# A change to a kernel

A Trainium2 kernel in raw Bass. Each change is traced through the code before it is run; then its result is given, and at the end why.

## The inputs

From the reference program:

~~~python
D_MODEL = 1024
BATCH = 1
SEQ = 512
DEPTH = 2
DEC_BATCH = 8
DEC_SEQ = 4
PAST_LEN = 512
PAGE_SIZE = 128
N_A_LAYERS = DEPTH // 2
N_B_LAYERS = DEPTH - N_A_LAYERS
D_FF = -(-8 * D_MODEL // (3 * 256)) * 256
CHUNK = 128
D_A = 2 * D_MODEL
A_GROUPS = 8
HEAD_DIM = 64
N_HEADS = D_MODEL // HEAD_DIM
N_KV_HEADS = 4
Q_PER_KV = N_HEADS // N_KV_HEADS
ROPE_DIM = HEAD_DIM // 4
ROPE_THETA = 500000.0
CMP_STRIDE = 16
CMP_LEN = 2 * CMP_STRIDE
SEL_BLOCK = 64
SEL_TOPK = 16
WINDOW = 512
Q_BLOCK = 128
N_BRANCH = 3
EPS = 1e-6
ATTN_SCALE = HEAD_DIM ** -0.5
kernel_name = 'yoco_gmlp_nsa_decode_step'
~~~

The reference program's inputs, by name, type and shape:

~~~text
x_prompt: float32 [1, 512, 1024]
x_sample: float32 [8, 4, 1024]
cache_kv_cmp: float32 [40, 128, 2, 4, 64]
cache_kv_slc: float32 [40, 128, 2, 4, 64]
state_kv_win: float32 [8, 512, 2, 4, 64]
page_table: int32 [8, 4]
norm_mix: float32 [2, 1024]
norm_ffn: float32 [2, 1024]
ffn_w_gate: float32 [2, 1024, 2816]
ffn_w_up: float32 [2, 1024, 2816]
ffn_w_down: float32 [2, 2816, 1024]
a_w_in: float32 [1, 1024, 4096]
a_ln_g: float32 [1, 2048]
a_ln_b: float32 [1, 2048]
a_w_spatial: float32 [1, 8, 128, 128]
a_b_spatial: float32 [1, 8, 128]
a_w_out: float32 [1, 2048, 1024]
kv_norm: float32 [1024]
kv_w: float32 [1024, 1536]
k_norm_cmp: float32 [64]
k_norm_slc: float32 [64]
k_norm_win: float32 [64]
cmp_pos_k: float32 [32, 64]
cmp_pos_v: float32 [32, 64]
cmp_w_k: float32 [32, 64, 64]
cmp_w_v: float32 [32, 64, 64]
b_w_in: float32 [1, 1024, 1072]
b_q_norm: float32 [1, 64]
b_w_out: float32 [1, 1024, 1024]
~~~

## The kernel

This version passes the check below. Parts that the changes do not touch are left out, as marked.

~~~python
import numpy as np
from contextlib import ExitStack
import concourse.bass as bass
from concourse import mybir
F32 = mybir.dt.float32
F32R = mybir.dt.float32r
I32 = mybir.dt.int32
ALU = mybir.AluOpType
ACT = mybir.ActivationFunctionType
AX = mybir.AxisListType
P = 128
D = 1024
KT = D // P
TP, NB, TS = 512, 8, 4
TD = NB * TS
T = TP + TD
HALF = T // 2
TT = TP // P + 1
PAD = TT * P - T
FF = 2816
DA = 2048
GA = 8
NH, NG, R, HD = 16, 4, 4, 64
NBR = 3
PAST, PAGE = 512, 128
PAGES = PAST // PAGE
NPOOL = 40
SUB, NCMP = 16, 31
NSEQ = 1 + NB
EPS = 1e-6
SCALE = HD ** -0.5
NEG = -1e30
FLOOR = -1e29
CW = 256
QT = TP // P
TILE_B = T * 4
ACTB = KT * TILE_B + PAD * 4
A_BASE = 1152
A_RAW = A_BASE
A_WH = A_RAW + 2 * KT * CW * 4
A_WL = A_WH + 2 * KT * CW * 4
A_HT = A_WL + 2 * KT * CW * 4
A_P0 = A_HT + KT * TILE_B
A_P1 = A_P0 + 2 * ACTB
A_P2 = A_P1 + 2 * ACTB
A_V = A_P2 + 2 * KT * TILE_B
A_SG = A_V + TT * DA * 4
A_C = A_SG + 2 * TILE_B
C_ID, C_ONE, C_KEPT = 0, 128, 256
C_TRIL, C_BD, C_REP, C_EARLY = 0, 128, 160, 192
C_BONE, C_CAUS, C_CMP = 0, 128, 256
# ... lines 52 to 54 left out
C_SEL = C_ROPE + TT * 16
C_HM = C_SEL + (NB // 2) * P
C_LATE = C_HM + NH
# ... lines 58 to 60 left out
    late = np.zeros((P, C_LATE), np.float32)
# ... lines 62 to 72 left out
    for qt in range(QT):
# ... lines 74 to 77 left out
    row = np.arange(P)
# ... lines 79 to 94 left out
        self.eng, self.sem, self.n, self.turn = eng, sem, 0, 0
    def put(self, ins):
        ins.then_inc(self.sem, 1)
        self.n += 1
    def settle(self):
        self.eng.wait_ge(self.sem, self.turn + self.n)
# ... lines 101 to 104 left out
        self.turn, self.at = i * per, self.n + per
# ... lines 106 to 112 left out
        self.unit = 0
# ... lines 114 to 116 left out
        at = (self.item, self.unit, self.use, self.up)
# ... lines 118 to 122 left out
def build_program(nc, x_prompt, x_sample, cache_kv_cmp, cache_kv_slc, state_kv_win, page_table,
# ... lines 124 to 131 left out
    def at(name, addr, shape, dt=F32):
        return nc.alloc_sbuf_tensor_at(name, shape, dt, offset=addr)
    def sem(name):
        return ctx.enter_context(nc.semaphore(name))
# ... lines 136 to 148 left out
    small = at("small", A_C + 1504, [P, 2, 16])
# ... lines 150 to 152 left out
    C_MS, C_RS, C_NIL = 48, 56, 64
    A_X = A_C + 1824
# ... lines 155 to 157 left out
    late = at("late", A_X, [P, C_LATE])
    hgain = at("hgain", A_X + C_LATE * 4, [P, 3, HD])
    gates = at("gates", A_X + C_LATE * 4 + 768, [P, TT, 3 * NH])
# ... lines 161 to 168 left out
    kvtok = at("kvtok", A_P2, [P, TT, NBR * 512])
    qTn = at("qTn", A_P2 + 30720, [P, KT, T])
    qTr = at("qTr", A_P2 + 30720 + KT * TILE_B, [P, KT, T])
    KTb = at("KTb", A_P2 + 30720 + 2 * KT * TILE_B, [P, 2, 2, PAST])
    knT = at("knT", A_P2 + 38912 + 2 * KT * TILE_B, [P, 2, 2, TD])
    assert A_P2 + 38912 + 2 * KT * TILE_B + 512 <= A_SG
    qtok = at("qtok", A_P0, [P, TT, D])
    gw = at("gw", A_P0 + 20480, [P, KT, 3 * NH])
    ksqt = at("ksqt", A_P0 + 22528, [P, TT, 512])
    qsqt = [at(f"qsqt{j}", A_V + 13312 + 5120 * j, [P, TT, CW]) for j in range(2)]
    gwh = at("gwh", A_V + 24576, [P, KT, 3 * NH], F32R)
    gwl = at("gwl", A_V + 26112, [P, KT, 3 * NH], F32R)
    gT = at("gT", A_V + 27648, [3 * NH, T])
    rt = at("rt", A_P0 + 32768, [P, 4, TT * NG * 8])
    assert 32768 + 16 * TT * NG * 8 <= 2 * ACTB
    W2 = at("W2", A_WH, [P, 2, SUB, HD])
    posr = at("posr", A_SG, [SUB, 2, P])
    posT = at("posT", A_SG + 1024, [P, 2, SUB])
    cbuf = [at(f"cbuf{j}", A_WH + 8192 + 8192 * j, [P, PAGES, 512]) for j in range(2)]
    T2 = at("T2", A_P1, [P, 2, NG, PAST])
    vc = at("vc", A_P0 + 20480, [NCMP, NSEQ, 256])
    kcr = at("kcr", A_P0 + 29696, [P, NSEQ, 2, NCMP])
    vcr = at("vcr", A_P1 + 16384, [P, NSEQ, 2, NCMP])
# ... lines 192 to 206 stand in the diff
    KTd = [KTb, at("KTd1", A_P2, [P, 2, 2, PAST])]
    gtmp = at("gtmp", A_SG + 2048, [P, NB // 2, NH, 3])
    PS = ctx.enter_context(nc.psum_tensor("PS", [P, 8, 512], F32))
    ident = cst[:, C_ID:C_ID + P]
    ones = cst[:, C_ONE:C_ONE + P]
# ... lines 212 to 229 left out
    s_out = sem("outputs_stored")
    tok_done = sem("token_major_stored")
    gate_mm, gate_done = sem("gate_products"), sem("gates_done")
    gw_hi, gw_lo, gate_st, gate_tr = sem("gate_weights_high"), sem("gate_weights_split"), sem("gates_stored"), sem("gates_turned")
    k_sq, k_ms, k_sd, k_done = sem("head_squares"), sem("head_means"), sem("head_deviations"), sem("heads_ready")
    t_done, t_evd, t_eva = sem("qk_transposed"), sem("qk_stored_dve"), sem("qk_stored_act")
    c_load = [sem("cmp_cache0"), sem("cmp_cache1")]
    c_tr, c_lo, c_up, c_mm, c_st = sem("cmp_transposed"), sem("cmp_lower"), sem("cmp_upper"), sem("cmp_products"), sem("cmp_stored")
# ... lines 238 to 244 stand in the diff
    kv_load = [sem(f"sample_cache{j}") for j in range(6)]
    d_tr, d_kd, d_ka = sem("sample_keys_transposed"), sem("sample_keys_dve"), sem("sample_keys_act")
    d_s, d_mx, d_ex, d_p = sem("sample_scores"), sem("sample_maxima"), sem("sample_exp"), sem("sample_probs")
    d_pt, d_ptd, d_pta, d_o, d_oe, d_ot, d_oh = (
# ... lines 249 to 263 left out
    at_ffn = [take_ffn()]
    at_kv = plan.take(6, 6)
    at_q = plan.take(4, 4)
    at_wo = plan.take(4, 4)
# ... lines 268 to 276 stand in the diff
    def pair_of(c):
        return (act1, act2)[c % 2]
    def psum_u(ps, mt):
        return PS[:, 4 * ps + 2 * mt:4 * ps + 2 * mt + 2, 0:HALF]
    def cols(x, c, n=1):
        return x[:, bass.ds(c, n), :] if not isinstance(c, int) else x[:, c:c + n, :]
    block = ctx.enter_context(nc.Block())
    @block.sync
    def _(sp):
# ... lines 286 to 294 left out
        def segment(at, w, turns, c0=0, r0=0, kn=KT, w_b=None):
            item = at[0]
            with sp.Fori(0, turns) as i:
                for s in range(2):
                    if w_b is None:
                        c = sp.snap(c0 + (2 * i + s) * CW)
                        src = block_of(w, r0, kn, c)
                    else:
                        c = sp.snap(c0 + i * CW)
                        src = block_of((w, w_b)[s], r0, kn, c)
# ... lines 305 to 315 left out
        sp.dma_start(xtok[0:TD, QT, :], x_sample.rearrange("b t d -> (b t) d")).then_inc(s_x[QT], 16)
        segment(at_v, a_w_in[0], 4, c0=DA)
        for j, g in enumerate((a_ln_g, a_ln_b)):
            sp.dma_start(ln_gb[:, j, :], g.to_broadcast([P, DA])).then_inc(s_ln, 16)
# ... lines 320 to 328 left out
        sp.dma_start(a_v_sample[0].rearrange("b t d -> (b t) d"), vt[0:TD, QT, :]).then_inc(s_out, 16)
# ... lines 330 to 332 left out
        sp.dma_start(late[:, :], c_late).then_inc(s_late, 16)
        for j, g in enumerate((b_q_norm[0], k_norm_slc, k_norm_win)):
            sp.dma_start(hgain[:, j, :], g.rearrange("(o d) -> o d", o=1).to_broadcast([P, HD])).then_inc(s_late, 16)
        for g2 in range(2):
            sp.dma_start(knc[64 * g2:64 * g2 + 64, :], k_norm_cmp.rearrange("(d o) -> d o", o=1)).then_inc(s_late, 16)
# ... lines 338 to 341 left out
        sp.dma_start(gw[:, :, :], b_w_in[0][:, D:D + 3 * NH].rearrange("(k p) n -> p k n", p=P)).then_inc(s_gw, 16)
# ... lines 343 to 346 left out
        for dst, dst_s, br in ((kv_cmp_prompt, kv_cmp_sample, 0), (kv_slc_prompt, kv_slc_sample, 1),
                               (kv_win_prompt, None, 2)):
            sp.dma_start(dst[0].rearrange("(t p) a g d -> p t (a g d)", p=P),
                         kvtok[:, 0:QT, 512 * br:512 * br + 512]).then_inc(s_out, 16)
            if dst_s is not None:
                sp.dma_start(dst_s.rearrange("b t a g d -> (b t) (a g d)"),
                             kvtok[0:TD, QT, 512 * br:512 * br + 512]).then_inc(s_out, 16)
        for b in range(NB):
            sp.dma_start(kv_win_sample[b, PAST - TS:PAST].rearrange("t a g d -> t (a g d)"),
                         kvtok[TS * b:TS * b + TS, QT, 1024:1536]).then_inc(s_out, 16)
        sp.wait_ge(halves, 2 * (at_q[1] + 4))
        for j, w in enumerate((cmp_w_k, cmp_w_v)):
# ... lines 359 to 361 left out
        def pages(dst, src, b, sem_):
            for pg in range(PAGES):
                v = sp.value_load(ptab[0:1, b * PAGES + pg:b * PAGES + pg + 1], min_val=0, max_val=NPOOL - 1)
                row = src.rearrange("n s a g d -> (n s) (a g d)")[bass.ds(v * PAGE, PAGE), :]
                sp.dma_start(dst[:, pg, :], row).then_inc(sem_, 16)
        sp.wait_ge(s_ptab, 16)
        for b in range(NB):
            if b >= 2:
                sp.wait_ge(c_tr, 4 * b)
            pages(cbuf[b % 2], cache_kv_cmp, b, c_load[b % 2])
        def sample(b):
            j = b % len(slots)
            pages(slots[j][:, 0], cache_kv_slc, b, kv_load[j])
            sp.dma_start(slots[j][:, 1],
                         state_kv_win[b].rearrange("(g p) a h d -> p g (a h d)", p=PAGE)).then_inc(kv_load[j], 16)
        sp.wait_ge(c_mm, 2 * NSEQ)
# ... lines 378 to 384 stand in the diff
        sp.wait_ge(d_o, 1)
        for b in range(6, NB):
            sample(b)
        sp.wait_ge(d_o, 2)
        with sp.Fori(0, 2) as i:
            for s in range(2):
# ... lines 391 to 393 left out
                v = b_w_out[0][:, bass.ds(c, CW)].rearrange("(p g r d) n -> p g d r n", p=2, g=2, r=R)
                for g2 in range(2):
                    for p in range(2):
                        sp.dma_start(raw[64 * g2:64 * g2 + 64, s, R * p:R * p + R, :], v[p, g2]).then_inc(loaded[s], 16)
        ffn(1)
        for t in range(TT):
            m = P if t < QT else TD
            sp.wait_ge(y_evd, t + 1)
            sp.wait_ge(y_eva, t + 1)
            dst = y_prompt[0, t * P:(t + 1) * P, :] if t < QT else y_sample.rearrange("b t d -> (b t) d")
            sp.dma_start(dst, ytok[t % 2][0:m, :]).then_inc(y_st[t % 2], 16)
        sp.wait_ge(y_st[0], 48)
        sp.wait_ge(y_st[1], 32)
        sp.wait_ge(s_out, OUTS)
    @block.tensor
    def _(pe):
        def item_a(rs, ps, n, use, X, kn=KT, fresh=None):
            xh, xl = X
            def products(mt, k):
                for W, Xp, last in ((wh, xh, False), (wh, xl, False), (wl, xh, True)):
                    for h in range(2):
                        mm = pe.matmul(PS[:, 4 * ps + 2 * mt + h, 0:HALF], W[:, rs, k, mt * P:mt * P + P],
                                       Xp[:, k * T + h * HALF:k * T + h * HALF + HALF],
                                       start=(k == 0 and W is wh and Xp is xh), stop=(k == kn - 1 and last))
                if k == kn - 1:
                    mm.then_inc(halves, 1)
# ... lines 420 to 431 left out
        def item_b(rs, ps, n, use, X, kn=KT, fresh=None):
            xh, xl = X
            def products(t, k):
                a = k * T + t * P
                for Xp, W in ((xh, wh), (xh, wl), (xl, wh)):
                    mm = pe.matmul(PS[:, 4 * ps + t // 2, t % 2 * CW:t % 2 * CW + CW], Xp[:, a:a + P], W[:, rs, k, :],
# ... lines 438 to 440 left out
            if fresh is None:
                for t in range(TT):
                    if t in (0, QT):
                        pe.wait_ge(free[ps], 2 * use + (t == QT) + 1)
                    for k in range(KT):
                        mm = products(t, k)
                    if t in (QT - 1, QT):
                        mm.then_inc(halves, 1)
            else:
# ... lines 450 to 454 left out
                for t in range(1, TT, 2):
                    for k in range(KT):
                        mm = products(t, k)
                mm.then_inc(halves, 2)
        def segment(item, at, turns, X, kn=KT, fresh=None):
# ... lines 460 to 569 left out
        for br in range(2):
# ... lines 571 to 577 left out
        bank = t_bank(n)
        for br in range(2):
# ... lines 580 to 586 left out
        for t in range(TT):
            m = P if t < QT else TD
            tr = pe.transpose(PS[0:m, 0, t * 48:t * 48 + 48], gT[:, t * P:t * P + m], ident[0:3 * NH, 0:3 * NH])
        tr.then_inc(gate_tr, 1)
        def turn_queries(t, p, bank):
            m = P if t < QT else TD
            for r in range(R):
                tr = pe.transpose(PS[:, bank, r * P:r * P + m], qtok[0:m, t, (R * p + r) * P:(R * p + r + 1) * P],
# ... lines 595 to 598 left out
        for bp in range(NB // 2):
            mm = pe.matmul(PS[:, 5, 48 * bp:48 * bp + 48], late[0:TD, C_SEL + bp * P:C_SEL + (bp + 1) * P],
# ... lines 601 to 603 left out
        for j in range(2):
            tr = pe.transpose(PS[:, 0, j * SUB:j * SUB + SUB], posr[:, j, :], ident[0:SUB, 0:SUB])
# ... lines 606 to 610 left out
        for j in range(2):
            for g2 in range(2):
                for l in range(SUB):
                    mm = pe.matmul(PS[64 * g2:64 * g2 + 64, 0, j:j + 1], W2[:, j, l, :], posT[:, j, l:l + 1],
# ... lines 615 to 623 left out
        def cmp_finish(q):
            pe.wait_ge(n_sq, q + 1)
            if q >= 1:
                pe.wait_ge(n_ms, q)
                pe.wait_ge(vc_done, q)
# ... lines 629 to 631 left out
            for p in range(2):
                tr = pe.transpose(PS[0:NCMP, 7, P + p * P:2 * P + p * P], vcr[:, q, p, :], ident)
            tr.then_inc(vc_tr, 1)
        def cmp_turn(x):
# ... lines 636 to 638 left out
            for p in range(2):
# ... lines 640 to 643 left out
                for pg in range(PAGES):
                    c0 = 256 * j + P * p
                    rows = kvtok[:, pg, c0:c0 + P] if q == 0 else cbuf[(q - 1) % 2][:, pg, c0:c0 + P]
                    tr = pe.transpose(PS[:, m % 4, pg * P:pg * P + P], rows, ident)
                tr.then_inc(c_tr, 1)
        def cmp_mix(x):
# ... lines 650 to 654 left out
            for l in range(SUB):
                for g2 in range(2):
                    rows = T2[:, j, g2:NG:2, l:l + SUB * (NCMP - 1) + 1:SUB]
                    mm = pe.matmul(PS[64 * g2:64 * g2 + 64, 4 + x % 2, 0:2 * NCMP], W2[:, j, l, :], rows,
                                   start=(l == 0), stop=(l == SUB - 1))
            mm.then_inc(c_mm, 1)
        pe.wait_ge(c_fin, 1)
        cmp_turn(0)
        for x in range(2 * NSEQ):
            if x + 1 < 2 * NSEQ:
                cmp_turn(x + 1)
            if x == 1:
                pe.wait_ge(g_d, 1)
            if x >= 2 and x % 2 == 0:
                cmp_finish(x // 2 - 1)
            if 4 <= x < 4 + TQ:
# ... lines 671 to 726 stand in the diff
            C = slots[b % len(slots)]
            pe.wait_ge(kv_load[b % len(slots)], 16 * (PAGES + 1) * (b // len(slots) + 1))
            for br in range(2):
                for p in range(2):
                    if b >= 1:
                        pe.wait_ge((d_kd, d_ka)[p], 2 * (b - 1) + br + 1)
                    for pg in range(PAGES):
                        tr = pe.transpose(PS[:, 2 * br + p, pg * P:pg * P + P], C[:, br, pg, P * p:P * p + P], ident)
                    tr.then_inc(d_tr, 1)
        def d_scores(b):
            bp, s = b // 2, b % 2
            rows = slice(64 * s, 64 * s + 64)
            if bp >= 1 and s == 0:
                pe.wait_ge(d_ex, 5 * bp)
            for br in range(2):
                pe.wait_ge(d_kd, 2 * b + br + 1)
                pe.wait_ge(d_ka, 2 * b + br + 1)
                for p in range(2):
                    pe.matmul(PS[rows, 4 + br, :], Qbd[:, 1, p, b, :], KTd[s][:, br, p, :], start=(p == 0), stop=(p == 1))
# ... lines 746 to 748 left out
            for p in range(2):
                mm = pe.matmul(PS[rows, 6, 2 * TD:2 * TD + NCMP], Qbd[:, 0, p, b, :], kcr[:, 1 + b, p, :],
                               start=(p == 0), stop=(p == 1))
            mm.then_inc(d_s, 1)
        def d_turn(bp):
            pe.wait_ge(d_p, 3 * bp + 3)
            for br in range(2):
                for pg in range(PAGES):
                    c0 = br * (PAST + TD) + pg * P
                    pe.transpose(PS[:, br, pg * P:pg * P + P], PD[:, c0:c0 + P], ident)
            for br in range(2):
                c0 = br * (PAST + TD) + PAST
                pe.transpose(PS[0:TD, 2, br * P:br * P + P], PD[:, c0:c0 + TD], ident)
            c0 = 2 * (PAST + TD)
            pe.transpose(PS[0:NCMP, 2, 2 * P:3 * P], PD[:, c0:c0 + NCMP], ident).then_inc(d_pt, 1)
        def d_weigh(bp):
# ... lines 765 to 768 left out
            for s in range(2):
                C = slots[(2 * bp + s) % len(slots)]
                rows = slice(64 * s, 64 * s + 64)
                out = PS[rows, 7, 0:256]
                for br in range(2):
# ... lines 774 to 776 left out
                    c0 = 512 * (1 + br) + 256
                    pe.matmul(out, PTn[:, br, rows], kvtok[0:TD, QT, c0:c0 + 256], start=False, stop=False)
                mm = pe.matmul(out, PTn[0:NCMP, 2, rows], vc[:, 1 + 2 * bp + s, :], start=False, stop=True)
            mm.then_inc(d_o, 1)
        def d_back(bp):
            pe.wait_ge(d_oe, bp + 1)
            for p in range(2):
                tr = pe.transpose(PS[:, 7, 256 + P * p:256 + P * p + P], od[:, P * p:P * p + P], ident)
# ... lines 785 to 791 stand in the diff
        d_keys(3)
        for bp in range(NB // 2):
            if bp + 1 < NB // 2:
                d_scores(2 * bp + 2)
# ... lines 796 to 798 left out
            if 2 * bp + 4 < NB:
                d_keys(2 * bp + 4)
            d_back(bp)
            if 2 * bp + 4 < NB:
# ... lines 803 to 808 left out
        for t in range(TT):
            m = P if t < QT else TD
            for half in range(2):
                bank = 2 * (t % 4) + half
                if t >= 4:
                    pe.wait_ge((y_evd, y_eva)[half], t - 3)
                for j in range(4):
                    tr = pe.transpose(PS[0:m, bank, j * P:j * P + P], hT[:, 4 * half + j, t * P:t * P + m], ident)
                tr.then_inc(y_tr, 1)
    def turned(n):
        bank = 1 + n % 4 if n < TK + TQ else 6
# ... lines 820 to 845 left out
    def _(act):
        def split(rs, n, turn, unit=None):
# ... lines 848 to 851 left out
        def segment(at, turns, evac, tail=True):
            item, unit, use, up = at
# ... lines 854 to 934 left out
        for c in range(2):
            item, unit, use, up = at_mix[c]
# ... lines 937 to 965 left out
        for br in range(2):
            c0 = 512 * (1 + br)
# ... lines 968 to 971 left out
        act.activation(gwh[:, :, :], gw[:, :, :], ACT.Copy).then_inc(gw_hi, 1)
        for q in range(NG):
# ... lines 974 to 980 left out
            act.activation(qsqt[s][:, :, :].rearrange("p t (r d) -> p t r d", d=HD), query(q), ACT.Square).then_inc(k_sq, 1)
# ... lines 982 to 984 left out
        for h in range(2):
            act.wait_ge(gate_mm, h + 1)
            act.activation(gT[:, h * HALF:h * HALF + HALF], PS[0:3 * NH, 5 * h, 0:HALF], ACT.Copy).then_inc(gate_st, 1)
        def take(n):
            act.wait_ge(t_done, n + 1)
            dst, src = turned(n)
            act.activation(dst, src, ACT.Copy).then_inc(t_eva, 1)
# ... lines 992 to 999 left out
        def lower(x):
            for m in (2 * x, 2 * x + 1):
                act.wait_ge(c_tr, m + 1)
                two = T2[:, x % 2, 2 * (m % 2), :]
                act.activation(two[0:64, :], PS[0:64, m % 4, :], ACT.Copy).then_inc(c_lo, 1)
                act.activation(two[64:P, 0:PAST - SUB], PS[0:64, m % 4, SUB:PAST], ACT.Copy).then_inc(c_lo, 1)
        def cmp_finish(q):
            act.wait_ge(n_ms, q + 1)
            act.activation(krs[:, q, :, :], krs[:, q, :, :], ACT.Sqrt).then_inc(c_sq, 1)
            act.wait_ge(vc_tr, q + 1)
            act.activation(vc[:, q, :], PS[0:NCMP, 7, P:3 * P], ACT.Copy).then_inc(vc_done, 1)
        lower(0)
        for x in range(2 * NSEQ):
            if x + 1 < 2 * NSEQ:
                lower(x + 1)
            if x >= 2 and x % 2 == 0:
                cmp_finish(x // 2 - 1)
# ... lines 1017 to 1052 stand in the diff
            for br in range(2):
                act.wait_ge(d_tr, 4 * b + 2 * br + 2)
                act.activation(KTd[b % 2][:, br, 1, :], PS[:, 2 * br + 1, :], ACT.Copy).then_inc(d_ka, 1)
        def d_exps(bp):
            act.wait_ge(d_mx, bp + 1)
            W = PAST + TD
            for j, (c0, n, src, row) in enumerate(((0, PAST, PS[:, 4, :], 1), (W, PAST, PS[:, 5, :], 2),
                                                   (PAST, TD, PS[:, 6, 0:TD], 1), (W + PAST, TD, PS[:, 6, TD:2 * TD], 2),
                                                   (2 * W, NCMP, PS[:, 6, 2 * TD:2 * TD + NCMP], 0))):
                act.activation(PD[:, c0:c0 + n], src, ACT.Exp, bias=small[:, 0, 3 + row:4 + row], scale=SCALE,
                               accum_out=small[:, 0, 6 + j:7 + j]).then_inc(d_ex, 1)
# ... lines 1064 to 1068 left out
        for bp in range(NB // 2):
            act.wait_ge(d_pt, bp + 1)
            act.activation(PTd[:, 4:8, :].rearrange("p k t -> p (k t)"), PS[:, 1, :], ACT.Copy).then_inc(d_pta, 1)
# ... lines 1072 to 1074 left out
            act.activation(od[:, :], PS[:, 7, 0:256], ACT.Copy).then_inc(d_oe, 1)
# ... lines 1076 to 1078 left out
            for p in range(2):
                for g2 in range(2):
                    act.activation(head_out(oT, p, g2, bp), head_psum(p, g2), ACT.Copy).then_inc(d_oh, 1)
            if 2 * bp + 4 < NB:
                d_keys(2 * bp + 5)
        act.wait_ge(d_oh, 4 * (NB // 2))
        split(0, at_wo[0], at_wo[0] // 2)
        for k in range(KT):
            act.activation(act0[0][:, k * T:(k + 1) * T], oT[:, k, :], ACT.Copy).then_inc(o_hi, 1)
# ... lines 1088 to 1099 left out
    def _(dve):
        link = Link(dve, dstep)
# ... lines 1102 to 1105 left out
        def segment(at, turns, evac, tail=True, steps=0):
            item, unit, use, up = at
# ... lines 1108 to 1294 left out
        for br in range(2):
# ... lines 1296 to 1299 left out
        for br in range(2):
            heads(key(br), 20 * br, 1 + br)
        for br in range(2):
# ... lines 1303 to 1348 left out
        def cmp_mean(q):
            dve.wait_ge(n_sum, q + 1)
            dve.wait_ge(vc_tr, q + 1)
            dve.tensor_scalar(krs[:, q, :, :].rearrange("p a n -> p (a n)"), PS[:, 7, 0:2 * NCMP], 1.0 / HD, EPS,
                              ALU.mult, ALU.add).then_inc(n_ms, 1)
        def cmp_norm(q):
# ... lines 1355 to 1357 left out
            dve.scalar_tensor_tensor(out=k, in0=k, scalar=knc[:, :], in1=r, op0=ALU.mult, op1=ALU.mult).then_inc(n_done, 1)
        def sample_queries(kind):
            q = (qTn, qTr)[kind]
            for p in range(2):
                for g2 in range(2):
                    g = 2 * p + g2
                    dst = Qbd[64 * g2:64 * g2 + 64, kind, p, :, 16 * g:16 * g + 16].rearrange("q b (r t) -> q b r t", r=R)
                    src = q[64 * g2:64 * g2 + 64, R * p:R * p + R, TP:T].rearrange("q r (b t) -> q b r t", b=NB)
                    dve.tensor_copy(dst, src).then_inc(q_bd, 1)
        upper(0)
        for x in range(2 * NSEQ):
# ... lines 1369 to 1373 left out
            if 1 <= x <= 2 * TT and x % 2 == 1:
                dve.wait_ge(t_done, TK + 2 * t + 2)
                rope_products(rows(t), NH, t, 0)
            elif 1 <= x <= 2 * TT:
                link.settle()
                rope_sums(rows(t), NH, t, 0)
                link.settle()
                dve.memset(small[:, 1, 2:3], 0.0).then_inc(k_done, 1)
            dve.wait_ge(c_mm, x + 1)
            q = x // 2
            dst = (kcr, vcr)[x % 2][:, q, :, :].rearrange("p a n -> p (a n)")
            dve.tensor_scalar(dst, PS[:, 4 + x % 2, 0:2 * NCMP], cbias[:, x % 2:x % 2 + 1], None, ALU.add).then_inc(c_st, 1)
            if x % 2 == 0:
                dve.wait_ge(c_st, x + 1)
                dve.tensor_tensor(ksq[:, q, :, :], kcr[:, q, :, :], kcr[:, q, :, :], ALU.mult).then_inc(n_sq, 1)
                if x >= 2:
                    cmp_norm(q - 1)
            if x == 4 + TQ:
                link(dve.memset(Qbd[:, :, :, :, :], 0.0))
                sample_queries(0)
            if x == 5 + TQ:
                dve.wait_ge(t_evd, (TK + TQ + 1) // 2)
                dve.wait_ge(t_eva, (TK + TQ) // 2 + TQ)
# ... lines 1397 to 1439 stand in the diff
                dve.wait_ge(s_out, OUTS)
            for br in range(2):
                dve.wait_ge(d_tr, 4 * b + 2 * br + 1)
                dve.tensor_copy(KTd[b % 2][:, br, 0, :], PS[:, 2 * br, :]).then_inc(d_kd, 1)
        def d_maxima(bp):
            dve.wait_ge(d_s, 2 * bp + 2)
            w = PS[:, 5, 0:TS]
            link.put(dve.tensor_tensor(w, w, late[:, C_WIN:C_WIN + TS], ALU.add))
            v = PS[:, 6, 0:2 * TD].rearrange("p (b t) -> p b t", b=2)
            link(dve.tensor_tensor(v, v, late[:, C_NEW + bp * TD:C_NEW + (bp + 1) * TD].unsqueeze(1).to_broadcast([P, 2, TD]), ALU.add))
            link.put(dve.tensor_reduce(small[:, 1, 2:4], v, AX.X, ALU.max))
            link.put(dve.tensor_reduce(small[:, 0, 0:1], PS[:, 6, 2 * TD:2 * TD + NCMP], AX.X, ALU.max))
            link(dve.tensor_reduce(small[:, 1, 0:2], PS[:, 4:6, :], AX.X, ALU.max))
            link(dve.tensor_tensor(small[:, 0, 1:3], small[:, 1, 0:2], small[:, 1, 2:4], ALU.max))
            dve.tensor_scalar(small[:, 0, 3:6], small[:, 0, 0:3], FLOOR, -SCALE, ALU.max, ALU.mult).then_inc(d_mx, 1)
        def d_scale(bp):
            dve.wait_ge(d_ex, 5 * bp + 5)
            f = small[:, 1, 4:7]
# ... lines 1458 to 1462 left out
            for j, (c0, n) in enumerate(((2 * W, NCMP), (0, W), (W, W))):
                v = PD[:, c0:c0 + n]
                dve.tensor_scalar(v, v, small[:, 1, 4 + j:5 + j], None, ALU.mult).then_inc(d_p, 1)
# ... lines 1466 to 1470 left out
        for bp in range(NB // 2):
# ... lines 1472 to 1475 left out
            dve.tensor_copy(PTn[0:NCMP, 2, :], PS[0:NCMP, 2, 2 * P:3 * P]).then_inc(d_ptd, 1)
            if bp + 1 < NB // 2:
                d_maxima(bp + 1)
            if 2 * bp + 4 < NB:
# ... lines 1480 to 1482 left out
        for k in range(KT):
            dve.wait_ge(o_hi, k + 1)
            dve.tensor_tensor(act0[1][:, k * T:(k + 1) * T], oT[:, k, :], act0[0][:, k * T:(k + 1) * T].bitcast(F32),
                              ALU.subtract).then_inc(o_lo, 1)
# ... lines 1487 to 1489 left out
        ffn(1)
        for t in range(TT):
            m = P if t < QT else TD
            dve.wait_ge(y_tr, 2 * t + 1)
# ... lines 1494 to 1499 stand in the diff
          'kv_norm', 'kv_w', 'k_norm_cmp', 'k_norm_slc', 'k_norm_win', 'cmp_pos_k', 'cmp_pos_v', 'cmp_w_k', 'cmp_w_v',
          'b_w_in', 'b_q_norm', 'b_w_out']
OUTPUTS = [("y_prompt", (1, TP, D)), ("y_sample", (NB, TS, D)),
           ("kv_cmp_prompt", (1, TP, 2, NG, HD)), ("kv_cmp_sample", (NB, TS, 2, NG, HD)),
           ("kv_slc_prompt", (1, TP, 2, NG, HD)), ("kv_slc_sample", (NB, TS, 2, NG, HD)),
           ("kv_win_prompt", (1, TP, 2, NG, HD)), ("kv_win_sample", (NB, PAST, 2, NG, HD)),
           ("a_v_sample", (1, NB, TS, DA))]
# ... lines 1507 to 1521 left out
~~~

## The check

Each version is built for the chip and then run in the instruction-level simulator with its race detector on. The run must end, and the outputs must be finite and agree with the reference within bounds. A version can fail by a data race, a semaphore race, a deadlock, NaN or inf, wrong values, a read of memory that it has not written, or a refusal by the build. The simulator fills memory that was never written with NaN and refuses most reads of bytes that still belong to an earlier tile.

## Change 1, to the kernel above

~~~diff
--- before.py
+++ after.py
@@ -192,15 +192,19 @@
     ksq = at("ksq", A_P1 + 18688, [P, NSEQ, 2, NCMP])
     krs = at("krs", A_P1 + 20992, [P, NSEQ, 2, NCMP])
     oT = at("oT", A_P1, [P, KT, T])
-    PTs = at("PTs", A_P1 + KT * TILE_B, [P, 2, PAST])
-    PTc = at("PTc", A_P1 + KT * TILE_B + 4096, [NCMP, P])
     Qbd = at("Qbd", A_P1 + 23552, [P, 2, 2, NB, 64])
-    PB = [at(f"PB{j}", A_P0 + 4224 * j, [P, 2 * PAST + 32]) for j in range(3)]
+    PB = at("PB", A_V, [P, 4, 2, PAST])
+    PTs = at("PTs", A_V + 16384, [P, 4, 2, PAST])
+    ecmp = at("ecmp", A_V + 32768, [P, 4, NH, 32])
+    PTc = at("PTc", A_P0, [P, QT, NG, P])
+    vcz = at("vcz", A_P0 + 8192, [P, NG, R, HD])
+    hst = at("hst", A_P0 + 12288, [P, 4, 8])
+    cstat = at("cstat", A_P0 + 12416, [P, 2, 4, NH])
     PD = at("PD", A_P0, [P, 2 * (PAST + TD) + 32])
     PTd = at("PTd", A_P0 + 4608, [P, 8, P])
     PTn = at("PTn", A_P0 + 8704, [TD, 3, P])
     od = at("od", A_P0 + 10240, [P, 256])
-    assert 3 * 4224 <= 20480 and A_P0 + 29696 + 2232 <= A_P1 and 23552 + 8192 <= 2 * ACTB
+    assert A_P0 + 29696 + 2232 <= A_P1 and 23552 + 8192 <= 2 * ACTB
     slots = [at(f"cache{j}", a, [P, 2, PAGES, 512])
              for j, a in enumerate((A_WH, A_WL, A_RAW, A_P2 + 30720, A_P2 + 30720 + 16384, A_P2 + 8192))]
     ytok = [at(f"ytok{j}", A_P1 + 4096 * j, [P, D]) for j in range(2)]
@@ -238,7 +242,10 @@
     c_ss, c_sd, c_fin = sem("cmp_position_products"), sem("cmp_positions_turned"), sem("cmp_bias_ready")
     n_sq, n_sum, n_ms, n_done = sem("cmp_squares"), sem("cmp_square_sums"), sem("cmp_mean_squares"), sem("cmp_keys_ready")
     vc_tr, vc_done = sem("cmp_values_transposed"), sem("cmp_values_ready")
-    a_s, a_mx, a_ex, a_p = sem("scores_done"), sem("row_maxima"), sem("exponentials"), sem("probs_scaled")
+    a_s, a_mx, a_ex, a_f, a_p = sem("scores_done"), sem("row_maxima"), sem("exponentials"), sem("inverse_sums"), sem("probs_scaled")
+    z_set, z_fill, b_s, b_sh, b_ex, b_p, b_pt, b_pe = (
+        sem("block_buffers_zeroed"), sem("block_values_placed"), sem("block_scores"), sem("block_scores_shifted"),
+        sem("block_exponentials"), sem("block_probs"), sem("block_probs_transposed"), sem("block_probsT_stored"))
     a_pt, a_ptd, a_pta, a_o, a_oh = (sem("probs_transposed"), sem("probsT_dve"), sem("probsT_act"),
                                      sem("heads_out"), sem("heads_stored"))
     q_bd, g_sel, g_d = sem("sample_queries"), sem("sample_gate_rows"), sem("sample_gates")
@@ -268,9 +275,14 @@
     at_ffn.append(take_ffn())
     ITEMS = plan.item
     BEFORE_NORM = [at_mixd[1], at_ffn[0]["down", 2], at_wo]
-    UNITS = QT * NH
-    def unit_of(u):
-        return u // NH, u % NH
+    PAIRS = QT * NH // 2
+    HALVES = 2 * PAIRS
+    def pair(u):
+        return u // (NH // 2), u % (NH // 2) // R, u % R
+    def block_column(qt, p, r):
+        return qt % 2 * 2 * R + p * R + r
+    def head(p, g2, r):
+        return (2 * p + g2) * R + r
     TK, TQ = 5, 2 * TT
     T_END = TK + 2 * TQ
     OUTS = 16 * (NB + 1 + 5 + NB)
@@ -378,7 +390,7 @@
         sp.wait_ge(w_ready, at_wo[0] + 2)
         for b in range(3):
             sample(b)
-        sp.wait_ge(a_o, UNITS)
+        sp.wait_ge(a_o, PAIRS)
         sp.wait_ge(s_out, OUTS)
         for b in range(3, 6):
             sample(b)
@@ -671,56 +683,79 @@
                 turn_roped(x - 4)
             cmp_mix(x)
         cmp_finish(NSEQ - 1)
-        def unit(u):
-            qt, h = unit_of(u)
-            g, r = h // R, h % R
-            return qt, g, r, g // 2, g % 2
-        def scores(u):
-            qt, g, r, p, g2 = unit(u)
-            lo, hi = 64 * g2, 64 * g2 + 64
-            q_cols = slice(qt * P, qt * P + P)
+        def block_scores():
+            for qt in range(QT):
+                for p in range(2):
+                    for r in range(R):
+                        for g2 in range(2):
+                            lo, hi = 64 * g2, 64 * g2 + 64
+                            bank, c0 = 4 + 2 * (qt // 2) + g2, 32 * block_column(qt, p, r)
+                            mm = pe.matmul(PS[:, bank, c0:c0 + NCMP], qTn[lo:hi, R * p + r, qt * P:qt * P + P],
+                                           kcr[lo:hi, 0, p, :], start=True, stop=True)
+            mm.then_inc(b_s, 1)
+        def block_turn():
+            pe.wait_ge(b_p, 1)
+            for qt in range(QT):
+                for g in range(NG):
+                    c = block_column(qt, g // 2, 0)
+                    tr = pe.transpose(PS[:, 4 + qt, g * P:g * P + P],
+                                      ecmp[:, 2 * (qt // 2) + g % 2, c:c + R, :].rearrange("p r n -> p (r n)"), ident)
+                tr.then_inc(b_pt, 1)
+        def scores(v):
+            (qt, p, r), br = pair(v // 2), v % 2
+            if v >= 2:
+                pe.wait_ge(a_ex, 2 * (v - 1))
+            for g2 in range(2):
+                lo, hi = 64 * g2, 64 * g2 + 64
+                mm = pe.matmul(PS[:, 2 * br + g2, 0:(qt + 1) * P], qTr[lo:hi, R * p + r, qt * P:qt * P + P],
+                               KTb[lo:hi, br, p, 0:(qt + 1) * P], start=True, stop=True)
+            mm.then_inc(a_s, 1)
+        def turn_probs(v):
+            qt = pair(v // 2)[0]
+            pe.wait_ge(a_p, 2 * v + 2)
+            for g2 in range(2):
+                e = 2 * v + g2
+                if e >= 3:
+                    pe.wait_ge((a_pta, a_ptd)[(e - 3) % 2], (e - 3) // 2 + 1)
+                else:
+                    pe.wait_ge(b_pe, QT)
+                for kt in range(qt + 1):
+                    tr = pe.transpose(PS[:, 5 + e % 3, kt * P:kt * P + P], PB[:, v % 4, g2, kt * P:kt * P + P], ident)
+                tr.then_inc(a_pt, 1)
+        def weigh(u):
+            qt, p, r = pair(u)
+            c = P * (u % 2)
+            pe.wait_ge(a_pta, 2 * u + 2)
+            pe.wait_ge(a_ptd, 2 * u + 2)
             if u >= 2:
-                pe.wait_ge(a_ex, 3 * (u - 1))
-            for br in range(2):
-                pe.matmul(PS[:, 2 * (u % 2) + br, 0:(qt + 1) * P], qTr[lo:hi, R * p + r, q_cols],
-                          KTb[lo:hi, br, p, 0:(qt + 1) * P], start=True, stop=True)
-            if u >= 1:
-                pe.wait_ge(a_ex, 3 * (u - 1) + 1)
-            pe.matmul(PS[:, 4, 0:NCMP], qTn[lo:hi, R * p + r, q_cols], kcr[lo:hi, 0, p, :],
-                      start=True, stop=True).then_inc(a_s, 1)
-        def turn_probs(u):
-            qt, g, r, p, g2 = unit(u)
-            pe.wait_ge(a_p, 3 * u + 3)
+                pe.wait_ge(a_oh, u - 1)
             for br in range(2):
                 for kt in range(qt + 1):
-                    pe.transpose(PS[:, 5 + br, kt * P:kt * P + P], PB[u % 3][:, br * PAST + kt * P:br * PAST + kt * P + P], ident)
-            if u == 0:
-                pe.wait_ge(n_ms, NSEQ)
-                pe.wait_ge(vc_done, NSEQ)
-            if u >= 1:
-                pe.wait_ge(a_oh, u)
-            pe.transpose(PS[0:NCMP, 7, 0:P], PB[u % 3][:, 2 * PAST:2 * PAST + NCMP], ident).then_inc(a_pt, 1)
-        def weigh(u):
-            qt, g, r, p, g2 = unit(u)
-            out = PS[64 * g2:64 * g2 + 64, 7, P:2 * P]
-            pe.wait_ge(a_ptd, 2 * u + 2)
-            pe.wait_ge(a_pta, u + 1)
-            for br in range(2):
-                for kt in range(qt + 1):
-                    c0 = 512 * (1 + br) + 256 + HD * g
-                    pe.matmul(out, kvtok[:, kt, c0:c0 + HD], PTs[:, br, kt * P:kt * P + P],
-                              start=(br == 0 and kt == 0), stop=False)
-            pe.matmul(out, vc[:, 0, HD * g:HD * g + HD], PTc[:, :], start=False, stop=True).then_inc(a_o, 1)
+                    for g2 in range(2):
+                        c0 = 512 * (1 + br) + 256 + HD * (2 * p + g2)
+                        pe.matmul(PS[64 * g2:64 * g2 + 64, 4, c:c + P], kvtok[:, kt, c0:c0 + HD],
+                                  PTs[:, (2 * u + br) % 4, g2, kt * P:kt * P + P],
+                                  start=(br == 0 and kt == 0), stop=False)
+            for g2 in range(2):
+                g = 2 * p + g2
+                mm = pe.matmul(PS[64 * g2:64 * g2 + 64, 4, c:c + P], vcz[:, g, r, :], PTc[:, qt, g, :], start=False, stop=True)
+            mm.then_inc(a_o, 1)
         pe.wait_ge(t_evd, (TK + TQ + 1) // 2)
         pe.wait_ge(t_eva, (TK + TQ) // 2 + TQ)
         pe.wait_ge(n_done, 1)
-        for i in range(UNITS + 3):
-            if i < UNITS:
+        pe.wait_ge(n_ms, NSEQ)
+        pe.wait_ge(vc_done, NSEQ)
+        block_scores()
+        for i in range(HALVES + 5):
+            if i < HALVES:
                 scores(i)
-            if i >= 3:
-                weigh(i - 3)
-            if 2 <= i < UNITS + 2:
-                turn_probs(i - 2)
+            if i == 2:
+                block_turn()
+                pe.wait_ge(z_fill, R)
+            if i >= 5 and i % 2 == 1:
+                weigh((i - 5) // 2)
+            if 3 <= i < HALVES + 3:
+                turn_probs(i - 3)
         pe.wait_ge(q_bd, 8)
         pe.wait_ge(n_done, NSEQ)
         def d_keys(b):
@@ -785,7 +820,7 @@
             tr.then_inc(d_ot, 1)
         d_keys(0)
         d_keys(1)
-        pe.wait_ge(a_oh, UNITS)
+        pe.wait_ge(a_oh, PAIRS)
         d_scores(0)
         d_scores(1)
         d_keys(2)
@@ -1017,36 +1052,44 @@
             if 4 <= x < 4 + TQ:
                 take(TK + TQ + x - 4)
         cmp_finish(NSEQ - 1)
-        def exps(u):
-            qt, par = unit_of(u)[0], u % 2
-            row = PB[u % 3]
+        act.wait_ge(z_set, 2)
+        for r in range(R):
+            act.activation(vcz[32 * r:32 * r + NCMP, :, r, :], vc[:, 0, :].rearrange("n (g d) -> n g d", g=NG),
+                           ACT.Copy).then_inc(z_fill, 1)
+        def exps(v):
+            qt, br = pair(v // 2)[0], v % 2
             W = (qt + 1) * P
-            act.wait_ge(a_mx, u + 1)
-            if u >= 3:
-                act.wait_ge(a_pt, u - 2)
-            for j, (dst, src) in enumerate(((row[:, 2 * PAST:2 * PAST + NCMP], PS[:, 4, 0:NCMP]),
-                                            (row[:, 0:W], PS[:, 2 * par, 0:W]),
-                                            (row[:, PAST:PAST + W], PS[:, 2 * par + 1, 0:W]))):
-                act.activation(dst, src, ACT.Exp, bias=small[:, par, 3 + j:4 + j], scale=SCALE,
-                               accum_out=small[:, par, 6 + j:7 + j]).then_inc(a_ex, 1)
+            act.wait_ge(a_mx, v + 1)
+            if v >= 4:
+                act.wait_ge(a_pt, 2 * v - 6)
+            for g2 in range(2):
+                act.activation(PB[:, v % 4, g2, 0:W], PS[:, 2 * br + g2, 0:W], ACT.Exp, bias=hst[:, v % 4, 2 + g2:3 + g2],
+                               scale=SCALE, accum_out=hst[:, v % 4, 4 + g2:5 + g2]).then_inc(a_ex, 1)
         def heads_out(u):
-            qt, h = unit_of(u)
-            g, r = h // R, h % R
-            lo = 64 * (g % 2)
+            qt, p, r = pair(u)
+            c = P * (u % 2)
             act.wait_ge(a_o, u + 1)
-            act.activation(oT[lo:lo + 64, R * (g // 2) + r, qt * P:qt * P + P], PS[lo:lo + 64, 7, P:2 * P],
-                           ACT.Copy).then_inc(a_oh, 1)
-        def probs_turned(u):
-            W = (unit_of(u)[0] + 1) * P
-            act.wait_ge(a_pt, u + 1)
-            act.activation(PTs[:, 0, 0:W], PS[:, 5, 0:W], ACT.Copy).then_inc(a_pta, 1)
-        for i in range(UNITS + 3):
-            if i >= 3:
-                heads_out(i - 3)
-            if i < UNITS:
+            act.activation(oT[:, R * p + r, qt * P:qt * P + P], PS[:, 4, c:c + P], ACT.Copy).then_inc(a_oh, 1)
+        def probs_turned(v):
+            u = v // 2
+            W = (pair(u)[0] + 1) * P
+            act.wait_ge(a_pt, 2 * v + 1)
+            if u >= 2:
+                act.wait_ge(a_o, u - 1)
+            act.activation(PTs[:, v % 4, 0, 0:W], PS[:, 5 + 2 * v % 3, 0:W], ACT.Copy).then_inc(a_pta, 1)
+        act.wait_ge(b_sh, 1)
+        act.activation(ecmp[:, :, :, 0:NCMP], ecmp[:, :, :, 0:NCMP], ACT.Exp, scale=SCALE).then_inc(b_ex, 1)
+        for i in range(HALVES + 6):
+            if i < HALVES:
                 exps(i)
-            if 2 <= i < UNITS + 2:
-                probs_turned(i - 2)
+            if i == 1:
+                for qt in range(QT):
+                    act.wait_ge(b_pt, qt + 1)
+                    act.activation(PTc[:, qt, :, :].rearrange("p g t -> p (g t)"), PS[:, 4 + qt, :], ACT.Copy).then_inc(b_pe, 1)
+            if i >= 6 and i % 2 == 0:
+                heads_out((i - 6) // 2)
+            if 3 <= i < HALVES + 3:
+                probs_turned(i - 3)
         def d_keys(b):
             if b == 1:
                 act.wait_ge(s_out, OUTS)
@@ -1397,43 +1440,63 @@
                 sample_queries(1)
         cmp_mean(NSEQ - 1)
         cmp_norm(NSEQ - 1)
-        for i in range(UNITS + 2):
-            new, old, par = i < UNITS, 1 <= i <= UNITS, i % 2
-            qt = unit_of(i)[0]
-            f = small[:, 1 - par, 9:12]
-            S2 = PS[:, 2 * par:2 * par + 2, :]
-            c = PS[:, 4, 0:NCMP]
-            if new:
-                dve.wait_ge(a_s, i + 1)
-                d = S2[:, :, qt * P:qt * P + P]
-                link.put(dve.tensor_tensor(d, d, late[:, C_CAUS:C_CAUS + P].unsqueeze(1).to_broadcast([P, 2, P]), ALU.add))
-                link.put(dve.tensor_tensor(c, c, late[:, C_CMP + qt * NCMP:C_CMP + (qt + 1) * NCMP], ALU.add))
-            if old:
-                dve.wait_ge(a_ex, 3 * i)
-                link.put(dve.tensor_scalar(f, small[:, 1 - par, 6:9], 1e-30, None, ALU.max))
-            link.settle()
-            if new:
-                link.put(dve.tensor_reduce(small[:, par, 1:3], S2[:, :, 0:(qt + 1) * P], AX.X, ALU.max))
-                link.put(dve.tensor_reduce(small[:, par, 0:1], c, AX.X, ALU.max))
-            if old:
-                link.put(dve.reciprocal(f, f))
-            link.settle()
-            if new:
-                dve.tensor_scalar(small[:, par, 3:6], small[:, par, 0:3], FLOOR, -SCALE, ALU.max, ALU.mult).then_inc(a_mx, 1)
-            if old:
-                u = i - 1
-                t, h = unit_of(u)
-                W = (t + 1) * P
-                link(dve.tensor_tensor(f, f, gates[:, t, 3 * h:3 * h + 3], ALU.mult))
-                for j, (c0, n) in enumerate(((2 * PAST, NCMP), (0, W), (PAST, W))):
-                    v = PB[u % 3][:, c0:c0 + n]
-                    dve.tensor_scalar(v, v, f[:, j:j + 1], None, ALU.mult).then_inc(a_p, 1)
-            if i >= 2:
-                u = i - 2
-                W = (unit_of(u)[0] + 1) * P
-                dve.wait_ge(a_pt, u + 1)
-                dve.tensor_copy(PTs[:, 1, 0:W], PS[:, 6, 0:W]).then_inc(a_ptd, 1)
-                dve.tensor_copy(PTc[:, :], PS[0:NCMP, 7, 0:P]).then_inc(a_ptd, 1)
+        def maxima(v):
+            qt, br = pair(v // 2)[0], v % 2
+            st = hst[:, v % 4, :]
+            S2 = PS[:, 2 * br:2 * br + 2, :]
+            d = S2[:, :, qt * P:qt * P + P]
+            dve.wait_ge(a_s, v + 1)
+            link(dve.tensor_tensor(d, d, late[:, C_CAUS:C_CAUS + P].unsqueeze(1).to_broadcast([P, 2, P]), ALU.add))
+            link(dve.tensor_reduce(st[:, 0:2], S2[:, :, 0:(qt + 1) * P], AX.X, ALU.max))
+            dve.tensor_scalar(st[:, 2:4], st[:, 0:2], FLOOR, -SCALE, ALU.max, ALU.mult).then_inc(a_mx, 1)
+        def inverse_sums(v):
+            f = hst[:, v % 4, 6:8]
+            dve.wait_ge(a_ex, 2 * v + 2)
+            link(dve.tensor_scalar(f, hst[:, v % 4, 4:6], 1e-30, None, ALU.max))
+            dve.reciprocal(f, f).then_inc(a_f, 1)
+        def probs_turned(v):
+            u = v // 2
+            W = (pair(u)[0] + 1) * P
+            dve.wait_ge(a_pt, 2 * v + 2)
+            if u >= 2:
+                dve.wait_ge(a_o, u - 1)
+            dve.tensor_copy(PTs[:, v % 4, 1, 0:W], PS[:, 5 + (2 * v + 1) % 3, 0:W]).then_inc(a_ptd, 1)
+        e = ecmp[:, :, :, 0:NCMP]
+        top, f = cstat[:, 0, :, :], cstat[:, 1, :, :]
+        def spread(x):
+            return x.unsqueeze(3).to_broadcast([P, 4, NH, NCMP])
+        dve.wait_ge(z_set, 2)
+        dve.wait_ge(b_s, 1)
+        for bank in range(4):
+            qt = bank // 2 * 2
+            mask = late[:, C_CMP + qt * NCMP:C_CMP + (qt + 2) * NCMP].rearrange("p (q n) -> p q n", q=2)
+            link.put(dve.tensor_tensor(
+                ecmp[:, bank, :, :].rearrange("p (q h) n -> p q h n", q=2)[:, :, :, 0:NCMP],
+                PS[:, 4 + bank, :].rearrange("p (q h n) -> p q h n", q=2, n=32)[:, :, :, 0:NCMP],
+                mask.unsqueeze(2).to_broadcast([P, 2, 2 * R, NCMP]), ALU.add))
+        link.settle()
+        link(dve.tensor_reduce(top, e, AX.X, ALU.max))
+        link(dve.tensor_scalar(top, top, FLOOR, None, ALU.max))
+        dve.tensor_tensor(e, e, spread(top), ALU.subtract).then_inc(b_sh, 1)
+        maxima(0)
+        dve.wait_ge(b_ex, 1)
+        link(dve.tensor_reduce(f, e, AX.X, ALU.add))
+        link(dve.tensor_scalar(f, f, 1e-30, None, ALU.max))
+        link(dve.reciprocal(f, f))
+        for bank in range(4):
+            qt, g2 = bank // 2 * 2, bank % 2
+            g = gates[:, qt:qt + 2, :].rearrange("p q (x g r j) -> p (q x) g r j", x=2, g=2, r=R)[:, :, g2, :, 0]
+            x = f[:, bank, :].rearrange("p (q r) -> p q r", r=R)
+            link.put(dve.tensor_tensor(x, x, g, ALU.mult))
+        link.settle()
+        dve.tensor_tensor(e, e, spread(f), ALU.mult).then_inc(b_p, 1)
+        for i in range(HALVES + 3):
+            if 1 <= i < HALVES:
+                maxima(i)
+            if 1 <= i <= HALVES:
+                inverse_sums(i - 1)
+            if i >= 3:
+                probs_turned(i - 3)
         W = PAST + TD
         def d_keys(b):
             if b == 1:
@@ -1494,6 +1557,18 @@
             if t >= 2:
                 dve.wait_ge(y_st[t % 2], 16 * (t // 2))
             dve.tensor_copy(ytok[t % 2][0:m, 0:512], PS[0:m, 2 * (t % 4), :]).then_inc(y_evd, 1)
+    @block.gpsimd
+    def _(pool):
+        pool.wait_ge(t_eva, (TK + TQ) // 2 + TQ)
+        pool.memset(ecmp[:, :, :, :], 0.0).then_inc(z_set, 1)
+        pool.memset(vcz[:, :, :, :], 0.0).then_inc(z_set, 1)
+        for v in range(HALVES):
+            (qt, p, r), br = pair(v // 2), v % 2
+            pool.wait_ge(a_f, v + 1)
+            for g2 in range(2):
+                x = PB[:, v % 4, g2, 0:(qt + 1) * P]
+                c = 3 * head(p, g2, r) + 1 + br
+                pool.tensor_scalar(x, x, hst[:, v % 4, 6 + g2:7 + g2], gates[:, qt, c:c + 1], ALU.mult, ALU.mult).then_inc(a_p, 1)
     ctx.close()
 INPUTS = ['x_prompt', 'x_sample', 'cache_kv_cmp', 'cache_kv_slc', 'state_kv_win', 'page_table', 'norm_mix', 'norm_ffn',
           'ffn_w_gate', 'ffn_w_up', 'ffn_w_down', 'a_w_in', 'a_ln_g', 'a_ln_b', 'a_w_spatial', 'a_b_spatial', 'a_w_out',
~~~

### Trace

1. Hunks in order.
- Buffers: PB, PTs and ecmp go to A_V; PTc, vcz, hst and cstat go to A_P0.
- Semaphores: a_f, z_set, z_fill, b_s, b_sh, b_ex, b_p, b_pt and b_pe are added.
- Counts: PAIRS = 32, HALVES = 64, plus `pair`, `block_column` and `head`.
- SP: waits `a_o` for PAIRS.
- PE: block_scores (banks 4-7), block_turn, scores (banks 0-3), turn_probs (banks 5-7), weigh (bank 4). `a_oh` waits for PAIRS.
- ACT: vcz fill, exps per half, heads_out, probs_turned, block exp, PTc copies.
- DVE: maxima, inverse_sums, probs_turned, block softmax.
- Pool: a new block with two memsets and the probability scaling.

2. Space. PB takes 4·2·512·4 = 16384 bytes, PTs the same, and ecmp 4·16·32·4 = 8192 from 32768, ending at 40960. A_V holds 5·2048·4 = 40960, so it fits exactly. In A_P0, PTc ends at 8192, vcz at 12288, hst at 12416, cstat at 12928. All lie inside qtok's 20480 bytes.

3. Who last used those bytes? qtok is read by PE transposes. Pool waits `t_eva, (TK + TQ) // 2 + TQ` = 17, the last roped turn, and PE transposes complete in issue order, so vcz may be cleared. PTc, hst and cstat are written after still later PE or DVE events. qsqt, gwh, gwl and gT end at 29824, under PB and PTs, and their readers precede `a_mx` or `a_pt`.

4. ecmp covers A_V + 32768 to 40960. If vt starts at A_V with 8192 bytes per row, that is row QT, which SP stores with `vt[0:TD, QT, :]` on `s_out`. Is this DMA read ordered before the Pool memset? Pool waits only `t_eva`. The printed waits for OUTS are in SP before sample 3 and at its end, and in `d_keys(1)` of ACT and DVE, all later. Lines 330-332 after the store, and vt's own declaration, are left out, so an earlier wait or an earlier overwrite cannot be seen. This stays open as a possible race; the store is issued a whole layer earlier.

5. block_scores. The column is qt%2·8 + 4p + r, bank 4 + 2(qt//2) + g2. First: qt=0, bank 4, column 0. Last: qt=3, p=1, r=3, g2=1, bank 7, floats 480 to 511. The row tile follows g2 and so does the bank, so two row tiles never share one. Bank 7 is freed by `n_ms, NSEQ` and `vc_done, NSEQ`; bank 6 by `t_eva`. For banks 4 and 5, DVE's last `c_st` stores precede `cmp_mean(NSEQ - 1)`, whose `n_ms` is waited for on a strict FIFO.

6. Block softmax. Four adds are put and settled; the mask pairs (0,1) and (2,3) match bank//2·2. A fully masked row gives about -1e30 + 1e29, so exp is 0; the sum is raised to 1e-30 and 0·1e30·gate is 0. No NaN arises. The gate view is [P, 4, 4] in (q x), r order, equal to the column order, with j = 0. Column 31 is never written by the adds and is read by the transposes; Pool's memset supplies it, closed by `dve.wait_ge(z_set, 2)`.

7. vcz. ACT copies 31 partitions from 0 to 32r, all aligned starts, after `z_set` 2. Does ACT read vc row 0 after its own write? PE's cmp_finish(1) waits `vc_done` 1 before its `vc_tr`, which ACT then waits for, so the write is ordered. PTc row 32r' + n against vcz, nonzero only where r' = r, yields the right head; PE waits `z_fill, R`.

8. Bank 4 to 7 handover. block_turn follows `b_p`. ACT copies bank 4+qt after `b_pt` qt+1 while PE fills the next bank. turn_probs e = 0 to 2 wait `b_pe, QT`. For e = 3, bank 5, the wait is `a_pta` 1; e = 6 waits `a_ptd` 2; e = 7 waits `a_pta` 3. Even e goes to ACT and odd e to DVE, so each names the right reader.

9. Bank 4 in weigh: does weigh(u) write one half while ACT reads the other? `a_oh, u - 1` covers only u-2. A PE write and an ACT read of one bank and quadrant collide whatever the columns, as the Trainium skill's PSUM page states. But weigh(u) also waits `a_pta, 2 * u + 2`, the copy v = 2u+1 at ACT's i = 2u+4. heads_out(u-1) stands in that same trip, before probs_turned. ScalarE's queue is strict FIFO by the same page, so heads_out(u-1) is over. Example: u = 1, i = 6, heads_out(0), then probs_turned(3). The conflict is closed by that program order.

10. Accumulation bits. `start` for each g2 clears bank 4 only in its own two quadrants. The earlier half's group is already finished and data is not cleared, so sums survive.

11. Reuse of rings. scores(v) waits `a_ex` 2(v-1), which ends exps(v-2) on those two banks. exps(v) waits `a_pt` 2v-6, that is turn_probs(v-4). That turn waited `a_p`, so Pool's reads of hst[v%4] are also over before inverse_sums(v) rewrites it. PTs slot v%4 waits `a_o, u - 1`, weigh(u-2). All hold.

12. Deadlock, first trips. PE issues block_scores, scores 0 and 1, then scores(2) needs `a_ex` 2. DVE gives `b_sh`, then maxima(0) before it waits `b_ex`; ACT gives `b_ex`, then exps(0). DVE reaches `b_p`, maxima(1), inverse_sums(0); PE runs block_turn; ACT does exps(1), then the PTc copies. At PE i = 3, turn_probs(0) needs Pool's `a_p` 2, fed by `a_f` 1. At i = 5, weigh(0) needs `a_pta` 2 from ACT's i = 4, which needs `a_mx` 5, from scores(4) at PE i = 4. It moves.

13. Last trips. PE i = 66 is turn_probs(63) and i = 67 is weigh(31); ACT i = 68 is heads_out(31), inside range(70); DVE i = 66 is probs_turned(63), inside range(67). Totals reach `a_o` 32 and `a_oh` 32, which SP and PE await.

14. Pool operands. `tensor_scalar` touches only SBUF with two fp32 [P, 1] scalars; column 3·head + 1 + br matches the branch gate. PE reads PB after `a_p` 2v+2. Pool never touches PSUM.

15. Sample phase. PD, PTd, PTn and od overlie PTc and vcz, but their writers follow `a_oh, PAIRS` through d_scores. Banks 5 to 7 are free since weigh(31) waited for both copies.

16. Weighing. The handshakes, banks and values close. The riskiest new access is the ecmp memset over A_V + 32768 against the stored vt row, which no printed line orders. The closest near-miss, bank 4, closes on `pe.wait_ge(a_pta, 2 * u + 2)`. With no fault certain on the printed lines, a pass is the likelier forecast, and a data race at ecmp the main alternative.

Verdict before the run: it passes the check (chance of passing: 64 in 100).

### Result

The version read memory that it had not written, or went out of bounds.

~~~text
RuntimeError: Attempt to read data for sbuf tensor KTb_85 (id: 42) accessed memory that's potentially conflicting with
  - ecmp_111 (line 133, 
~~~

## Trying a fix

The message refuses a read of `KTb` because `ecmp` has claimed its bytes; the text is cut at `ecmp`'s "line 133". `KT * TILE_B` is 17408, so `A_V` is `A_P2 + 34816`, and the P2 buffers run on into it: `qTn` ends at `A_V + 13312`, `qTr` at 30720, `KTb` at 38912, `knT` at 39424. The change puts `ecmp` at 32768 to 40960; Pool clears it after `t_eva`, and `scores` then reads `KTb`. The same slip puts `PB` on `qTn` and `qTr`, and `PTs` on `qTr` and `KTb`. All three need bytes idle throughout prompt attention: the raw and low weight areas, and P0's old `qtok` space once `hst` and `cstat` leave it. Samples 1 and 2, loaded there early, must then follow `a_o`; sample 0 can stay early.

~~~diff
--- before.py
+++ after.py
@@ -194,11 +194,11 @@
     oT = at("oT", A_P1, [P, KT, T])
     Qbd = at("Qbd", A_P1 + 23552, [P, 2, 2, NB, 64])
-    PB = at("PB", A_V, [P, 4, 2, PAST])
-    PTs = at("PTs", A_V + 16384, [P, 4, 2, PAST])
-    ecmp = at("ecmp", A_V + 32768, [P, 4, NH, 32])
+    PB = at("PB", A_RAW, [P, 4, 2, PAST])
+    PTs = at("PTs", A_WL, [P, 4, 2, PAST])
+    ecmp = at("ecmp", A_P0 + 12288, [P, 4, NH, 32])
     PTc = at("PTc", A_P0, [P, QT, NG, P])
     vcz = at("vcz", A_P0 + 8192, [P, NG, R, HD])
-    hst = at("hst", A_P0 + 12288, [P, 4, 8])
-    cstat = at("cstat", A_P0 + 12416, [P, 2, 4, NH])
+    hst = at("hst", A_P0 + 31936, [P, 4, 8])
+    cstat = at("cstat", A_P0 + 32064, [P, 2, 4, NH])
     PD = at("PD", A_P0, [P, 2 * (PAST + TD) + 32])
     PTd = at("PTd", A_P0 + 4608, [P, 8, P])
@@ -389,9 +389,8 @@
         sp.wait_ge(c_mm, 2 * NSEQ)
         sp.wait_ge(w_ready, at_wo[0] + 2)
-        for b in range(3):
-            sample(b)
+        sample(0)
         sp.wait_ge(a_o, PAIRS)
         sp.wait_ge(s_out, OUTS)
-        for b in range(3, 6):
+        for b in range(1, 6):
             sample(b)
         sp.wait_ge(d_o, 1)
~~~

`PB` and `PTs` fill 16384 bytes each of the raw and low areas; `ecmp` ends at P0's 20480, below `vc`; `cstat` ends at 32576, above `kcr` and below `rt`. `a_o` at `PAIRS` follows every read of `PB` and `PTs`, so samples 1 and 2 may overwrite them, and the load counts are unchanged. The weight areas' last readers likely precede attention. The remaining risk is a second fault that the early stop hid in the new handshakes; a pass is likelier. Chance of passing: 77 in 100.

The patched version passed the check.

The run confirms that the new places cure the overlap, with all the ring and block work kept; it tests no hunk alone, proves no chip run, and leaves the weight areas' last readers a guess at left-out lines. Samples 1 and 2 no longer load during prompt attention, and they now wait for `s_out` at `OUTS` as well, which the same slots did not need before. The printed `assert` could also bound `ecmp` and `cstat`.

## Why change 1 failed

The deciding rule, one live owner per byte, comes from the code. Before the change `PB` and `PTs` lay in P0 and P1, away from the keys.

Trip v=0 reads bytes 0 to 512 of `KTb`, outside `ecmp`; v=1 starts at byte 4096, inside, so it is likely the refused read.

A chip would be harmed: `scores(3)` waits for `exps(1)`, whose `a_mx` follows `b_p`, so its keys are already block probabilities.

The trace in hindsight. Step 2 closed on "it fits exactly", adding sizes inside `A_V` without asking what already lived there. Step 3 listed only dead tenants (`qsqt`, `gwh`, `gwl`, `gT`) and missed the live ones that run on from `A_P2`.

`PB` covers the first 3072 bytes of `qTr` besides the end of `qTn`, and `PTs` the rest of `qTr` from `A_V + 16384` and the first 2048 bytes of `KTb`. Step 11's waits hold between the rings' own users, but step 16's "banks and values close" is false for the values: later `scores` trips read these queries and keys. Its "no fault certain on the printed lines" is false too, since the printed addresses alone show the overlap.

Step 4 had the right buffer but the wrong neighbour. It feared a stored `vt` row and left that open, where printed `KTb` already ruled the place out. Its "an earlier overwrite cannot be seen" is false as well: the printed addresses put `KTb` and `knT` on those bytes. The patched version has no `ecmp` there, so that suspicion does not apply to it.

To carry over. When a change places buffers at fixed addresses, reduce every `at(...)` base to one common origin and list each tensor whose range meets the new one, including tensors named from another base, then check who still reads or writes it.
